# Gated recurrence and attention mixer with a product-key expert feed-forward layer

A Trainium2 kernel in Tile, and a series of changes to it. Each change is traced through the code, then its result is given.

Nine blocks of 128 tokens pass through `mixer` in three `GROUPS`, each group with its own freshly opened pools in `mp`; TensorE forms each projection from three float32r products of high and low halves, and ScalarE, VectorE and GpSimd do the elementwise work. The query-key scores of every block and head are stored in `s_d`, and `select(b)` later loads them, takes the best sixteen experts per head and computes their weights. The closures of `select` and `build_g` mostly wait in the deque `fill` and are traced by `tick`, many of them between projections, so that their work runs beside the next group's mixer. Blocks in `DENSE` then go through all experts with a weight table in `G_d`, and blocks in `GATHER` fetch expert rows by indirect DMA. Waits are derived from the accesses to each tile, and a slot of a tag passes to its next tile when every access to the earlier one is done.

## The inputs

The reference program's inputs, by name, type and shape:

~~~text
x_prompt: float32 [1, 1024, 1024]
x_sample: float32 [8, 16, 1024]
cache_k: float32 [1, 8, 512, 16, 64]
cache_v: float32 [1, 8, 512, 16, 64]
state_conv: float32 [1, 8, 3, 1024]
state_lru: float32 [1, 8, 1024]
norm_mix: float32 [1, 1024]
w_in: float32 [1, 1024, 7168]
rel_table: float32 [1, 16, 257]
conv_w: float32 [1, 4, 1024]
conv_b: float32 [1, 1024]
lru_wr: float32 [1, 16, 64, 64]
lru_br: float32 [1, 1024]
lru_wi: float32 [1, 16, 64, 64]
lru_bi: float32 [1, 1024]
lru_lambda: float32 [1, 1024]
w_branch_attn: float32 [1, 1024, 1024]
w_branch_lru: float32 [1, 1024, 1024]
w_out: float32 [1, 1024, 1024]
norm_ffn: float32 [1, 1024]
peer_wq: float32 [1, 1024, 2048]
peer_keys1: float32 [1, 8, 128, 128]
peer_keys2: float32 [1, 8, 128, 128]
peer_u: float32 [1, 16384, 1024]
peer_v: float32 [1, 16384, 1024]
norm_final: float32 [1024]
~~~

## The kernel

This version passes the check below. Parts that the changes do not touch are left out, as marked.

~~~python
from collections import deque
from contextlib import ExitStack
import numpy as np
import concourse.bass as bass
import concourse.tile as tile
from concourse import mybir
from concourse._compat import with_exitstack
F32 = mybir.dt.float32
U32 = mybir.dt.uint32
I32 = mybir.dt.int32
U16 = mybir.dt.uint16
F32R = mybir.dt.float32r
F16 = mybir.dt.float16
BF16 = mybir.dt.bfloat16
ACTF = mybir.ActivationFunctionType
ALU = mybir.AluOpType
AX = mybir.AxisListType
D = 1024
KT = 8
NPB = 8
SB = 8
NB = 9
TT = NB * 128
NH = 16
EPS = 1e-6
NEG = -1e30
LOW = -3e38
GELU_A = 0.044715
GELU_C = 0.7978845608028654
CQ, CK, CV, CX, CG, CGA, CGR = (8 * i for i in range(7))
GROUPS = ((0, 1, SB), (2, 3, 4), (5, 6, 7))
DENSE = (SB, 1, 3, 4)
GATHER = (0, 2, 5, 6, 7)
ROW_BUFS = 6
RAW_BUFS = 4
S_BUFS = (9, 8, 8)
SELECT = ((0, 1, SB), (2, 3, 4), (5, 6, 7))
RATE = (0, 1.0, 1.0)
FIRST = 2.0
LO_DVE = (1, 9999, 9999, 3)
ECH = 4
def r32(ap):
    return ap.bitcast(F32R)
@with_exitstack
def kernel_body(ctx, tc, a):
    nc = tc.nc
    V, S, P, T = nc.vector, nc.scalar, nc.gpsimd, nc.tensor
    const = ctx.enter_context(tc.tile_pool(name="const", bufs=1))
    w_p = ctx.enter_context(tc.tile_pool(name="w", bufs=2))
    g_p = ctx.enter_context(tc.tile_pool(name="g", bufs=ROW_BUFS))
    res_p = ctx.enter_context(tc.tile_pool(name="res", bufs=1))
    sel_p = ctx.enter_context(tc.tile_pool(name="sel", bufs=1))
    tk = ctx.enter_context(tc.tile_pool(name="tk", bufs=1))
    sm_p = ctx.enter_context(tc.tile_pool(name="sm", bufs=4))
    dr_p = ctx.enter_context(tc.tile_pool(name="dr", bufs=1, space=bass.MemoryType.DRAM))
    ps_p = ctx.enter_context(tc.tile_pool(name="ps_p", bufs=2, space=bass.MemoryType.PSUM))
    ps_s = ctx.enter_context(tc.tile_pool(name="ps_s", bufs=3, space=bass.MemoryType.PSUM))
    ident = const.tile([128, 128], F32, name="ident")
    nc.sync.dma_start(ident, a["ident"])
    par = const.tile([128, 9, 8], F32, name="par")
    nc.sync.dma_start(par, a["par"])
    (CW0, CW1, CW2, CW3, C_B, B_R, B_I, LAM, GAIN) = range(9)
    far = const.tile([128, 16], F32, name="far")
    nc.sync.dma_start(far, a["far_p"])
    nfar = const.tile([128, 16], F32, name="nfar")
    V.tensor_scalar(nfar, far, -1.0, None, op0=ALU.mult)
    far_s = const.tile([128, 2], F32, name="far_s")
    nc.sync.dma_start(far_s, a["far_s"])
    iota = const.tile([128, 128], F16, name="iota")
    P.iota(iota, pattern=[[1, 128]], base=0, channel_multiplier=0, allow_small_or_imprecise_dtypes=True)
    xr_last = const.tile([128, 8, 3], F32, name="xr_last")
    h_last = const.tile([128, 8], F32, name="h_last")
    V.memset(xr_last, 0.0)
    V.memset(h_last, 0.0)
    st_conv = const.tile([128, 8, 8, 3], F32, name="st_conv")
    nc.sync.dma_start(st_conv, a["st_conv"])
    st_lru = const.tile([128, 8, 8], F32, name="st_lru")
    nc.sync.dma_start(st_lru, a["st_lru"])
    conv_s = const.tile([128, 8, 8, 3], F32, name="conv_s")
    rms = const.tile([128, NB], F32, name="rms")
    lru_s = const.tile([128, 8, 8], F32, name="lru_s")
    hb = const.tile([128, 2, 8], F32, name="hb")
    V.tensor_scalar(hb, par[:, B_R:B_I + 1, :], 0.5, None, op0=ALU.mult)
    sp = const.tile([128, 8], F32, name="sp")
    t0 = const.tile([128, 8], F32, name="sp0")
    t1 = const.tile([128, 8], F32, name="sp1")
    t2 = const.tile([128, 8], F32, name="sp2")
    lam = par[:, LAM, :]
    V.tensor_scalar(t0, lam, -1.0, None, op0=ALU.mult)
    V.tensor_tensor(t1, lam, t0, op=ALU.min)
    S.activation(t1, t1, ACTF.Exp)
    V.tensor_scalar(t2, t1, 2.0, None, op0=ALU.add)
    V.reciprocal(t2, t2)
    V.tensor_tensor(t1, t1, t2, op=ALU.mult)
    V.tensor_tensor(t2, t1, t1, op=ALU.mult)
    V.memset(sp, 1.0 / 17.0)
    for n in (15, 13, 11, 9, 7, 5, 3, 1):
        V.tensor_tensor(sp, sp, t2, op=ALU.mult)
        V.tensor_scalar(sp, sp, 1.0 / n, None, op0=ALU.add)
    V.scalar_tensor_tensor(sp, t1, 2.0, sp, op0=ALU.mult, op1=ALU.mult)
    V.scalar_tensor_tensor(sp, t0, 0.0, sp, op0=ALU.max, op1=ALU.add)
    sp4 = const.tile([128, 8], F32, name="sp4")
    V.tensor_scalar(sp4, sp, 4.0, None, op0=ALU.mult)
    sp4n = const.tile([128, 8], F32, name="sp4n")
    V.tensor_scalar(sp4n, sp, -4.0, None, op0=ALU.mult)
    xt_d = {b: dr_p.tile([128, D], F32, name=f"xt_d{b}") for b in range(NB)}
    s_d = {b: dr_p.tile([8, 128, 2, 128], F32, name=f"s_d{b}") for b in range(NB)}
    e_d = {b: dr_p.tile([128, 128], I32, name=f"e_d{b}") for b in GATHER}
    g_d = {b: dr_p.tile([128, 128], F32, name=f"g_d{b}") for b in GATHER}
    tab_d = {b: dr_p.tile([128, 4, 128], F32, name=f"tab_d{b}") for b in DENSE}
    x2_d = {b: dr_p.tile([128, D], F32, name=f"x2_d{b}") for b in range(NB)}
    def rstd_of(ss, q_="", r=None):
        m = sm_p.tile([128, 1], F32, name="rs_m" + q_)
        V.tensor_scalar(m, ss, 1.0 / D, EPS, op0=ALU.mult, op1=ALU.add)
        if r is None:
            r = sm_p.tile([128, 1], F32, name="rs_r" + q_)
        S.activation(r, m, ACTF.Sqrt)
        V.reciprocal(r, r)
        q = sm_p.tile([128, 1], F32, name="rs_q" + q_)
        V.tensor_tensor(q, r, r, op=ALU.mult)
        V.tensor_tensor(q, q, m, op=ALU.mult)
        V.tensor_scalar(q, q, -0.5, 1.5, op0=ALU.mult, op1=ALU.add)
        V.tensor_tensor(r, r, q, op=ALU.mult)
        return r
    def ssq(x, junk, q_=""):
        ss = sm_p.tile([128, 1], F32, name="ss" + q_)
        S.activation(junk, x, ACTF.Square, accum_out=ss)
        return ss
    def split(hi, lo, src, eng):
        S.copy(r32(hi), src)
        eng.tensor_tensor(r32(lo), src, hi, op=ALU.subtract)
    nw = [0]
    phase = [0]
    def load_split(src, hi=None, lo=None, shape=(128, KT, 128)):
        raw = w_p.tile(list(shape), F32, name="raw", tag="raw", bufs=RAW_BUFS)
        nc.sync.dma_start(raw, src)
        if hi is None:
            hi = w_p.tile(list(shape), F32, name="hi", tag="hi")
            lo = w_p.tile(list(shape), F32, name="lo", tag="lo")
        nw[0] += 1
        split(hi, lo, raw, V if nw[0] % LO_DVE[phase[0]] == 0 else P)
        return hi, lo
    def mm3(out, l, r, first, last):
        (lh, ll), (rh, rl) = l, r
        T.matmul(out, r32(lh), r32(rh), start=first, stop=False)
        T.matmul(out, r32(lh), r32(rl), start=False, stop=False)
        T.matmul(out, r32(ll), r32(rh), start=False, stop=last)
    def proj(src, x, Tn):
        hi, lo = load_split(src)
        ps = ps_p.tile([128, Tn], F32, name="pp", tag="pp")
        for k in range(KT):
            mm3(ps, (hi[:, k, :], lo[:, k, :]), (x[:, 0, k, 0:Tn], x[:, 1, k, 0:Tn]), k == 0, k == KT - 1)
        return ps
    def transpose_in(x, dst, c0):
        pt = ps_s.tile([128, 8, 128], F32, name="tr", tag="S")
        for k in range(8):
            T.transpose(pt[:, k, :], x[:, k * 128:(k + 1) * 128], ident)
        split(dst[:, 0, :, c0:c0 + 128], dst[:, 1, :, c0:c0 + 128], pt, V)
    fill = deque()
    def tick(n=1):
        for _ in range(n):
            if fill:
                fill.popleft()()
    def mixer(mp, blocks, t0, rate, after):
        nb = len(blocks)
        Tn = nb * 128
        pb = [b for b in blocks if b < NPB]
        Tp = len(pb) * 128
        samp = SB in blocks
        due = [0.0, 0]
        def scr(shape, name, dt=F32):
            return mp["s"].tile(shape, dt, name=name, tag="s")
        def pair(name):
            return mp["big"].tile([128, 2, KT, Tn], F32, name=name, tag="big")
        def pj(src, x):
            ps = proj(src, x, Tn)
            due[0] += FIRST if rate and due[1] < 15 else rate
            while due[0] >= 1.0:
                due[0] -= 1.0
                due[1] += 1
                tick()
            return ps
        xn = pair("xn")
        gain = w_p.tile([128, D], F32, name="gain", tag="raw", bufs=RAW_BUFS)
        nc.sync.dma_start(gain, a["norm_mix"].to_broadcast([128, D]))
        for i, b in enumerate(blocks):
            x = w_p.tile([128, D], F32, name="x", tag="hi")
            nc.sync.dma_start(x, a["x"][b])
            xs = w_p.tile([128, D], F32, name="xs", tag="lo")
            r = rstd_of(ssq(x, xs))
            V.scalar_tensor_tensor(xs, x, r, gain, op0=ALU.mult, op1=ALU.mult)
            transpose_in(xs, xn, i * 128)
        ol = pair("ol")
        def lru_in(c):
            ps = pj(a["w_in"][CX + c], xn)
            bd = mp["b"].tile([128, 2, 128], F32, name="bd")
            nc.sync.dma_start(bd, a["lru_bd"][c])
            xr = scr([128, 3 + Tn], "xr")
            xc = scr([128, Tn], "xc")
            V.tensor_copy(xr[:, 0:3], xr_last[:, c, :])
            S.copy(xr[:, 3:3 + Tp], ps[:, 0:Tp])
            if samp:
                xq = sm_p.tile([128, 8, 19], F32, name="xq", bufs=1)
                V.tensor_copy(xq[:, :, 0:3], st_conv[:, c])
                S.copy(xq[:, :, 3:19], ps[:, Tp:Tn].rearrange("p (s t) -> p s t", s=8))
            V.tensor_copy(xr_last[:, c, :], xr[:, Tp:Tp + 3])
            S.activation(xc[:, 0:Tp], xr[:, 0:Tp], ACTF.Identity, scale=par[:, CW0, c:c + 1],
                         bias=par[:, C_B, c:c + 1])
            for i in range(1, 4):
                V.scalar_tensor_tensor(xc[:, 0:Tp], xr[:, i:i + Tp], par[:, CW0 + i, c:c + 1], xc[:, 0:Tp],
                                       op0=ALU.mult, op1=ALU.add)
            if samp:
                V.tensor_copy(conv_s[:, c], xq[:, :, 16:19])
                xcs = xc[:, Tp:Tn].rearrange("p (s t) -> p s t", s=8)
                V.tensor_scalar(xcs, xq[:, :, 0:16], par[:, CW0, c:c + 1], par[:, C_B, c:c + 1],
                                op0=ALU.mult, op1=ALU.add)
                for i in range(1, 4):
                    V.scalar_tensor_tensor(xcs, xq[:, :, i:i + 16], par[:, CW0 + i, c:c + 1], xcs,
                                           op0=ALU.mult, op1=ALU.add)
            return bd, xc
        def lru_gelu(c):
            ps = pj(a["w_in"][CG + c], xn)
            gb = mp["b"].tile([128, Tn], F32, name="gb", tag="qs", bufs=1)
            S.copy(gb, ps)
            q = scr([128, Tn], "gq")
            S.activation(q, gb, ACTF.Square)
            V.tensor_scalar(q, q, GELU_A, 1.0, op0=ALU.mult, op1=ALU.add)
            P.tensor_tensor(q, q, gb, op=ALU.mult)
            S.activation(q, q, ACTF.Tanh, scale=GELU_C)
            V.scalar_tensor_tensor(gb, q, 1.0, gb, op0=ALU.add, op1=ALU.mult)
            return gb
        def lru_gates(c, bd, xc, gb):
            pr = ps_p.tile([128, Tn], F32, name="pp", tag="pp")
            T.matmul(pr, bd[:, 0, :], xc, start=True, stop=True)
            tr = scr([128, Tn], "tr")
            S.activation(tr, pr, ACTF.Tanh, scale=0.5, bias=hb[:, 0, c:c + 1])
            pi = ps_p.tile([128, Tn], F32, name="pp", tag="pp")
# ... lines 238 to 252 left out
            if samp:
                bs = xc[:, Tp:Tn].rearrange("p (s t) -> p s t", s=8)[:, :, 0:1]
                as_ = av[:, Tp:Tn].rearrange("p (s t) -> p s t", s=8)[:, :, 0:1]
                ah = sm_p.tile([128, 8, 1], F32, name="ah")
# ... lines 257 to 270 left out
        mr_d = dr_p.tile([KT, 128, Tn], F32, name=f"mr_d{blocks[0]}")
        def gate(col):
            pg = pj(a["w_in"][col], xn)
            tg = scr([128, Tn], "tg")
            S.activation(tg, pg, ACTF.Tanh, scale=0.5)
            return tg
# ... lines 277 to 287 left out
        q_d = dr_p.tile([8, 128, 128], F32, name="q_d") if samp else None
        def softmax(s, n, bias, near):
# ... lines 290 to 294 left out
            mx = sm_p.tile([128, 1], F32, name="mx")
            V.tensor_reduce(out=mx, in_=sv, axis=AX.XY if n > 512 else AX.X, op=ALU.max, negate=True)
            p = scr([128, n], "p")
            sm = sm_p.tile([128, 1], F32, name="sum")
            S.activation(p.rearrange("p (a c) -> p a c", a=2) if n > 512 else p, sv, ACTF.Exp, bias=mx,
                         accum_out=sm)
            V.reciprocal(sm, sm)
            S.activation(p, p, ACTF.Copy, scale=sm)
            return p
        def turn(s, p, n):
            pT = scr([128, n // 128, 128], "pT")
            nk = n // 128
            for m in range(2 if nk > 4 else 1):
                n0, n1 = 4 * m, min(4 * m + 4, nk)
                for k in range(n0, n1):
                    T.transpose(s[:, m, (k - n0) * 128:(k - n0 + 1) * 128], p[:, k * 128:(k + 1) * 128], ident)
                S.copy(pT[:, n0:n1, :].rearrange("p k q -> p (k q)"), s[:, m, 0:(n1 - n0) * 128])
            return pT
        def qkv(hp, st):
            c0 = nprev * 128
            def q_():
                pq = pj(a["w_in"][CQ + hp], xn)
                st["q"] = qT = scr([128, Tn], "qT")
                S.activation(qT, pq, ACTF.Copy, scale=0.125)
                if samp:
                    nc.scalar.dma_start(q_d[hp], qT[:, Tp:Tn])
                st["b"] = bias = mp["b"].tile([128, 2, 256], F32, name="bias")
                nc.sync.dma_start(bias, a["bias_p"][2 * hp:2 * hp + 2].rearrange("h p c -> p h c"))
                for e in range(2):
                    S.activation(bias[:, e, :], bias[:, e, :], ACTF.Identity,
                                 bias=nfar[:, 2 * hp + e:2 * hp + e + 1])
            def store(dst, src, order):
                for i, b in enumerate(blocks):
                    if i == 0 or b != blocks[i - 1] + 1:
                        n = 1
                        while i + n < nb and blocks[i + n] == b + n:
                            n += 1
                        nc.scalar.dma_start(dst(b, n).rearrange(order), src[:, nprev + i:nprev + i + n, :])
            def k_():
                st["k"] = kT = mp["kv"].tile([128, nprev + nb, 128], F32, name="kT")
                if nprev:
                    nc.sync.dma_start(kT[:, 0:nprev, :],
                                      a["k_all"][w0:w0 + nprev, hp].rearrange("b c t -> c b t"))
                pk = pj(a["w_in"][CK + hp], xn)
                S.copy(kT.rearrange("p b t -> p (b t)")[:, c0:c0 + Tn], pk)
                store(lambda b, n: a["k_all"][b:b + n, hp], kT, "b c t -> c b t")
            def v_():
                st["v"] = vv = mp["kv"].tile([128, nprev + nb, 128], F32, name="vv")
                if nprev:
                    nc.sync.dma_start(vv[:, 0:nprev, :],
                                      a["v_all"][w0:w0 + nprev, :, hp, :].rearrange("b t c -> t b c"))
                pv = pj(a["w_in"][CV + hp], xn)
                vT = scr([128, Tn], "vT")
                S.copy(vT, pv)
                pt = ps_p.tile([128, 4, 128], F32, name="tr", tag="pp")
                for i in range(nb):
                    T.transpose(pt[:, i, :], vT[:, i * 128:(i + 1) * 128], ident)
                S.copy(vv[:, nprev:nprev + nb, :], pt[:, 0:nb, :])
                store(lambda b, n: a["v_all"][b:b + n, :, hp, :], vv, "b t c -> t b c")
            return [q_, k_, v_]
        po_of = {}
        def prompt_unit(hp, st, i, b, e):
# ... lines 357 to 362 left out
            def first():
                s = ps_s.tile([128, 2, 512], F32, name="S", tag="S")
                nh = 320 if n > 512 else n
                kf = st["k"].rearrange("p b t -> p (b t)")
                for m in range(n // nh):
                    T.matmul(s[:, m, 0:nh], st["q"][r0:r0 + 64, i * 128:(i + 1) * 128],
                             kf[r0:r0 + 64, ko + m * nh:ko + (m + 1) * nh], start=True, stop=True)
                if b >= 4:
                    V.memset(s[64:128, 0, 0:64], NEG)
                return s, softmax(s, n, st["b"][:, e, 256 - near:256], near)
            def second(pT):
                if e == 0:
                    po_of[hp, i] = ps_p.tile([128, 128], F32, name="pp", tag="pp")
                po = po_of[hp, i]
                for k in range(nk):
                    T.matmul(po[r0:r0 + 64, :], st["v"][:, kb0 - w0 + k, r0:r0 + 64], pT[:, k, :],
                             start=(k == 0), stop=(k == nk - 1))
                if e == 1:
                    c1 = slice(i * 128, (i + 1) * 128)
                    split(oa[:, 0, hp, c1], oa[:, 1, hp, c1], po, V)
            return first, lambda s, p: turn(s, p, n), second
        held = {}
        def sample_unit(hg, sq):
            def load():
                if sq == 0:
                    held["k"] = mp["b"].tile([128, 4, 128], F32, name="kns", tag="kns", bufs=1)
                    nc.sync.dma_start(held["k"], a["k_all"][SB, hg * 4:hg * 4 + 4].rearrange("h c t -> c h t"))
                    held["v"] = mp["b"].tile([128, 4, 128], F32, name="vns", tag="vns", bufs=1)
                    nc.sync.dma_start(held["v"], a["v_all"][SB, :, hg * 4:hg * 4 + 4, :])
                    held["q"] = mp["b"].tile([128, 4, 128], F32, name="qs", tag="qs", bufs=1)
                    nc.sync.dma_start(held["q"], q_d[hg * 4:hg * 4 + 4].rearrange("h c t -> c h t"))
                    held["b"] = mp["b"].tile([128, 128], F32, name="bs1", tag="bs1", bufs=1)
                    nc.sync.dma_start(held["b"], a["bias_s1"][hg])
            def first():
                load()
                vns["v"] = held["v"]
                qbd = mp["b"].tile([128, 4, 32], F32, name="qbd")
# ... lines 400 to 403 left out
                bs = mp["b"].tile([128, 256], F32, name="bs")
# ... lines 405 to 407 left out
                s = ps_s.tile([128, 2, 512], F32, name="S", tag="S")
                for i in range(4):
                    r = slice(32 * i, 32 * i + 32)
                    ck = mp["c"].tile([128, 512], F32, name="ck", tag="c")
# ... lines 412 to 417 left out
            def second(pT):
                po = ps_p.tile([128, 128], F32, name="pp", tag="pp")
                for i in range(4):
                    cv = mp["c"].tile([128, 4, 128], F32, name="cv", tag="c")
# ... lines 422 to 428 left out
                pt = ps_p.tile([128, 4, 2, 16], F32, name="tr", tag="pp")
# ... lines 430 to 437 left out
        def step(unit, between=()):
            old = late.popleft() if len(late) > 1 or unit is None else None
            if old:
                pT = old[0][1](*old[1])
            if unit:
                late.append((unit, unit[0]()))
            for f in between:
                f()
            if old:
                old[0][2](pT)
        tg_d = dr_p.tile([KT, 128, Tn], F32, name=f"tg_d{blocks[0]}")
        def gate_a(c):
            def go():
                nc.sync.dma_start(tg_d[c], gate(CGA + c))
            return go
# ... lines 453 to 465 left out
        if samp:
            for sq in range(8):
                step(sample_unit(1, sq), [gate_a(sq)] if sq >= 2 else ())
        while late:
            step(None)
        mg = pair("mg")
        for c in range(KT):
# ... lines 473 to 482 left out
        for c in range(KT):
            pm = pj(a["w_o"][c], mg)
            x2c = (mp["c"].tile([128, Tn], F32, name="x2c", tag="c") if c < 4 else
                   mp["kv"].tile([128, Tn], F32, name="x2c", tag=("kT", "vv")[c % 2]))
            x2T.append(x2c)
            xT = scr([128, Tn], "xT")
            nc.sync.dma_start(xT, a["xT"][c, :, t0:t0 + Tn])
            V.scalar_tensor_tensor(x2c, pm, 0.5, xT, op0=ALU.mult, op1=ALU.add)
            gc = par[:, GAIN, c:c + 1]
            S.activation(r32(xt2[:, 0, c, :]), x2c, ACTF.Copy, scale=gc)
            V.scalar_tensor_tensor(r32(xt2[:, 1, c, :]), x2c, gc, xt2[:, 0, c, :], op0=ALU.mult, op1=ALU.subtract)
        def tokens(i):
            b = blocks[i]
            pt = ps_s.tile([128, 8, 128], F32, name="tr", tag="S")
            for k in range(8):
                T.transpose(pt[:, k, :], x2T[k][:, i * 128:(i + 1) * 128], ident)
            hs = []
            ss = sm_p.tile([128, 2], F32, name="ss2")
            for m in range(2):
                x2 = scr([128, 512], "x2")
                S.copy(x2, pt[:, 4 * m:4 * m + 4, :].rearrange("p k t -> p (k t)"))
                nc.scalar.dma_start(x2_d[b][:, m * 512:m * 512 + 512], x2)
                sq = scr([128, 512], "sq")
                S.activation(sq, x2, ACTF.Square, accum_out=ss[:, m:m + 1])
                hs.append((x2, sq))
            V.tensor_tensor(ss[:, 0:1], ss[:, 0:1], ss[:, 1:2], op=ALU.add)
            r = rstd_of(ss[:, 0:1], "", rms[:, b:b + 1])
            for m, (x2, xt) in enumerate(hs):
                V.scalar_tensor_tensor(xt, x2, r, gain[:, m * 512:m * 512 + 512], op0=ALU.mult, op1=ALU.mult)
                nc.scalar.dma_start(xt_d[b][:, m * 512:m * 512 + 512], xt)
        def wq(h):
            keys = mp["b"].tile([128, 2, 128], F32, name="keys", tag="bd")
            nc.sync.dma_start(keys, a["keysT"][h])
            qs = []
            for hf in range(2):
                pq = pj(a["wq"][2 * h + hf], xt2)
                q = scr([128, Tn], "pq")
                S.copy(q, pq)
                qs.append(q)
            return keys, qs
        def scores(h, keys, qs):
            for i, b in enumerate(blocks):
                if i % 2 == 0:
                    tag = ("bias", "kns", "bias", "vns")[(2 * h + i // 2) % 4]
                    so = mp["b"].tile([128, 2, 2, 128], F32, name="so", tag=tag, bufs=2 if tag == "bias" else 1)
                sc = ps_p.tile([128, 2, 128], F32, name="pp", tag="pp")
                for hf in range(2):
                    T.matmul(sc[:, hf, :], qs[hf][:, i * 128:(i + 1) * 128], keys[:, hf, :], start=True, stop=True)
                S.copy(so[:, i % 2], sc)
                nc.scalar.dma_start(s_d[b][h], so[:, i % 2])
        gain = w_p.tile([128, D], F32, name="gain", tag="raw", bufs=RAW_BUFS)
        nc.sync.dma_start(gain, a["norm_ffn"].to_broadcast([128, D]))
        prev = wq(0)
        for h in range(8):
            nxt = wq(h + 1) if h < 7 else None
            if h < nb:
                tokens(h)
            scores(h, *prev)
            if h in after:
                after[h]()
            prev = nxt
    def select(b):
        st = {}
        def head(h):
            def go():
                if h == 0:
                    st["v"] = tk.tile([128, 2, 8, 16], F32, name="val")
                    st["i"] = tk.tile([128, 2, 8, 16], U16, name="idx")
                sc = tk.tile([128, 2, 128], F32, name="sc", bufs=2)
                nc.sync.dma_start(sc, s_d[b][h])
                for hf in range(2):
                    v, ix = st["v"][:, hf], st["i"][:, hf]
                    V.max(v[:, h, 0:8], sc[:, hf, :])
                    V.max_index(ix[:, h, 0:8], v[:, h, 0:8], sc[:, hf, :])
                    V.match_replace(sc[:, hf, :], v[:, h, 0:8], sc[:, hf, :], LOW)
                    V.max(v[:, h, 8:16], sc[:, hf, :])
                    V.max_index(ix[:, h, 8:16], v[:, h, 8:16], sc[:, hf, :])
            return go
        def candidates():
            val = st["v"].rearrange("p f h k -> p (f h k)")
            V.tensor_scalar(val, val, rms[:, b:b + 1], None, op0=ALU.mult)
            v1, v2 = st["v"][:, 0], st["v"][:, 1]
            st["c"] = cand = tk.tile([128, 8, 64], F32, name="cand")
            for dst, a0, na, nbb in ((0, 0, 1, 16), (16, 1, 3, 8), (40, 4, 4, 4), (56, 8, 8, 1)):
                V.tensor_tensor(
                    cand[:, :, dst:dst + na * nbb].rearrange("p h (a b) -> p h a b", a=na),
                    v1[:, :, a0:a0 + na].unsqueeze(3).to_broadcast([128, 8, na, nbb]),
                    v2[:, :, 0:nbb].unsqueeze(2).to_broadcast([128, 8, na, nbb]), op=ALU.add)
            st["ts"] = tk.tile([128, 8, 16], F32, name="ts")
            st["tp"] = tk.tile([128, 8, 16], U32, name="tp")
        def pick(h0):
            def go():
                ts, tp, cand = st["ts"], st["tp"], st["c"]
                for h in range(h0, h0 + 4):
                    V.max(ts[:, h, 0:8], cand[:, h, :])
                    V.max_index(tp[:, h, 0:8], ts[:, h, 0:8], cand[:, h, :])
                    V.match_replace(cand[:, h, :], ts[:, h, 0:8], cand[:, h, :], LOW)
                    V.max(ts[:, h, 8:16], cand[:, h, :])
                    V.max_index(tp[:, h, 8:16], ts[:, h, 8:16], cand[:, h, :])
            return go
        def ranks():
            tpf = st["tp"].rearrange("p h k -> p (h k)")
            pf = tk.tile([128, 128], F32, name="pf")
            V.tensor_copy(pf, tpf)
            m1 = tk.tile([128, 128], F32, name="m1")
            m2 = tk.tile([128, 128], F32, name="m2")
            m3 = tk.tile([128, 128], F32, name="m3")
            V.tensor_scalar(m1, pf, 16.0, None, op0=ALU.is_ge)
            V.tensor_scalar(m2, pf, 40.0, None, op0=ALU.is_ge)
            V.tensor_scalar(m3, pf, 56.0, None, op0=ALU.is_ge)
            st["ra"] = ra = tk.tile([128, 128], F32, name="ra")
            st["rb"] = rb = tk.tile([128, 128], F32, name="rb", tag="pf")
            sh = tk.tile([128, 128], U32, name="sh")
            tf = tk.tile([128, 128], F32, name="tf")
            def comb(out, c0, c1, c2, c3):
                V.tensor_scalar(tf, m1, float(c1), float(c0), op0=ALU.mult, op1=ALU.add)
                V.scalar_tensor_tensor(tf, m2, float(c2), tf, op0=ALU.mult, op1=ALU.add)
                V.scalar_tensor_tensor(out, m3, float(c3), tf, op0=ALU.mult, op1=ALU.add)
# ... lines 601 to 607 left out
        def lookup(hf):
            def go():
                rk = st["ra"] if hf == 0 else st["rb"]
                xf = tk.tile([128, 8, 16], F32, name=f"xf{hf}", tag=f"m{1 + 2 * hf}")
                V.tensor_copy(xf, st["i"][:, hf])
                st["e", hf] = res = tk.tile([128, 8, 16], F32, name=f"i{hf}", tag=("m2", "tf")[hf])
                for q in range(2):
                    oh = tk.tile([128, 4, 16, 16], BF16, name="oh", tag="cand")
# ... lines 616 to 622 left out
        def weights():
            ts = st["ts"]
            ii = [st["e", hf].rearrange("p h k -> p (h k)") for hf in range(2)]
            g = tk.tile([128, 8, 16], F32, name="gd", tag="pf")
            V.tensor_tensor(g, ts, ts[:, :, 0:1].to_broadcast([128, 8, 16]), op=ALU.subtract)
            S.activation(g, g, ACTF.Exp)
            sm = tk.tile([128, 8], F32, name="gs")
# ... lines 630 to 635 left out
            else:
                ei = tk.tile([128, 128], I32, name="ei", tag="ra")
# ... lines 638 to 640 left out
        def tables(ii, gf):
            pt = ps_p.tile([128, 4, 128], F32, name="tr", tag="pp")
            for n, src in enumerate((ii[0], ii[1], gf)):
                T.transpose(pt[:, n, :], src, ident)
            tab = tk.tile([128, 4, 128], F32, name="tab", tag="cand")
            S.copy(tab[:, 0:2, :], pt[:, 0:2, :])
            gh = tk.tile([128, 128], F16, name="gh")
# ... lines 648 to 651 left out
            rc = tk.tile([128, 128], F32, name="rc", tag="m1")
# ... lines 653 to 657 left out
    def finish(b, x2, tmp, q_=""):
        r = rstd_of(ssq(x2, tmp, q_), q_)
        nc.sync.dma_start(tmp, a["norm_final"].to_broadcast([128, D]))
        V.scalar_tensor_tensor(x2, x2, r, tmp, op0=ALU.mult, op1=ALU.mult)
        nc.sync.dma_start(a["y"][b], x2)
    def gather_rows(table, ei, j):
        t = g_p.tile([128, D], F32, name="row", tag="g")
        P.indirect_dma_start(out=t, out_offset=None, in_=table,
                             in_offset=bass.IndirectOffsetOnAxis(ap=ei[:, j:j + 1], axis=0))
        return t
    def gather(b):
        ei = sel_p.tile([128, 128], I32, name="ei")
        nc.sync.dma_start(ei, e_d[b])
        hh = sel_p.tile([128, 128], F32, name="hh")
        xt = res_p.tile([128, D], F32, name="xt")
# ... lines 673 to 676 left out
        g = sel_p.tile([128, 128], F32, name="gw")
        nc.sync.dma_start(g, g_d[b])
        x2 = res_p.tile([128, D], F32, name="x2")
        nc.sync.dma_start(x2, x2_d[b])
        q = sel_p.tile([128, 128], F32, name="q")
# ... lines 682 to 684 left out
        else:
            V.tensor_tensor(q, hh, hh, op=ALU.mult)
            V.tensor_scalar(q, q, GELU_A, 1.0, op0=ALU.mult, op1=ALU.add)
            V.tensor_tensor(q, q, hh, op=ALU.mult)
            S.activation(q, q, ACTF.Tanh, scale=GELU_C)
            V.scalar_tensor_tensor(q, q, 1.0, hh, op0=ALU.add, op1=ALU.mult)
            V.scalar_tensor_tensor(q, q, 0.5, g, op0=ALU.mult, op1=ALU.mult)
# ... lines 692 to 694 left out
        tmp = g_p.tile([128, D], F32, name="yf", tag="g")
        finish(b, x2, tmp, "g")
    peer_v = a["peer_v"].rearrange("e p d -> (e p) d")
    NCH = 4 * len(DENSE)
    G_d = dr_p.tile([NCH, 128, 128, 32], F32, name="G_d")
    def build_g(gp, b):
        n0 = 4 * DENSE.index(b)
        st = {}
        def part(c, t4):
            def go():
                if c == 0 and t4 == 0:
                    st["t"] = gp["st"].tile([128, 4, 128], F32, name="tab")
                    nc.sync.dma_start(st["t"], tab_d[b])
                if t4 == 0:
                    st["s"] = gp["st"].tile([128, 128, 32], F32, name="st")
                tab, sg = st["t"], st["s"]
                oh = gp["oh"].tile([128, 4, 3, 128], F16, name="oh1")
                t = c * 32 + t4 * 4
                V.tensor_tensor(oh[:, :, 0, :], iota.unsqueeze(1).to_broadcast([128, 4, 128]),
                                tab[:, 1, t:t + 4].unsqueeze(2).to_broadcast([128, 4, 128]), op=ALU.is_equal)
                for j in range(4):
                    t = c * 32 + t4 * 4 + j
                    V.tensor_scalar(oh[:, j, 1, :], iota, tab[:, 0, t:t + 1], tab[:, 2, t:t + 1],
                                    op0=ALU.is_equal, op1=ALU.mult)
                    S.activation(oh[:, j, 2, :], oh[:, j, 1, :], ACTF.Copy, scale=tab[:, 3, t:t + 1])
                later.append(lambda: products(c, t4, oh, sg))
                if len(later) > 1:
                    later.popleft()()
            return go
        def products(c, t4, oh, sg):
            pg = ps_p.tile([128, 4, 128], F32, name="pg", tag="pp")
            for j in range(4):
                for n in range(2):
                    T.matmul(pg[:, j, :], oh[:, j, 0, :], oh[:, j, 1 + n, :], start=(n == 0), stop=(n == 1))
            S.activation(sg[:, :, t4 * 4:t4 * 4 + 4].rearrange("p i t -> p t i"), pg, ACTF.Copy,
                         scale=2.0 ** -14)
            if t4 == 7:
                nc.sync.dma_start(G_d[n0 + c], sg)
        later = deque()
        return [part(c, t4) for c in range(4) for t4 in range(8)] + [lambda: later.popleft()()]
    def dense(dp):
        nd = len(DENSE)
        Td = nd * 128
        xt2 = dp["x"].tile([128, 2, KT, Td], F32, name="xd")
        accs = []
        for i, b in enumerate(DENSE):
            x = w_p.tile([128, D], F32, name="xt", tag="lo")
            nc.sync.dma_start(x, xt_d[b])
            transpose_in(x, xt2, i * 128)
            acc = dp["x"].tile([128, D], F32, name=f"acc{i}")
            nc.sync.dma_start(acc, x2_d[b])
            accs.append(acc)
        def u_phase(e, gt):
            tick(2)
            ps = ps_p.tile([128, Td], F32, name="pp", tag="pp")
# ... lines 750 to 752 left out
            wh = dp["w"].tile([128, Td], F32, name="wh")
            wl = dp["w"].tile([128, Td], F32, name="wl")
            w = dp["w"].tile([128, Td], F32, name="wf", bufs=1)
# ... lines 756 to 760 left out
        def load_v(e):
            vh = dp["v"].tile([128, D], F32, name="vh")
            vl = dp["v"].tile([128, D], F32, name="vl")
            return load_split(a["peer_v"][e], vh, vl, (128, D))
        def load_g(c):
            gt = dp["g"].tile([128, NCH, ECH, 32], F32, name="gt")
            nc.sync.dma_start(gt, G_d[:, :, c * ECH:(c + 1) * ECH, :].rearrange("n p i t -> p n i t"))
            return gt
        kept = [ps_s.tile([128, 2, 512], F32, name="S", tag="S") for _ in range(2)]
        def v_phase(c, ws, vs):
            for i in (2, 0, 3, 1):
                held = i < len(kept)
                po = kept[i] if held else ps_s.tile([128, 2, 512], F32, name="S", tag="S")
                c1 = slice(i * 128, i * 128 + 128)
                for n, ((wh, wl), (vh, vl)) in enumerate(zip(ws, vs)):
                    for q, (l, r) in enumerate(((wh, vh), (wh, vl), (wl, vh))):
                        for m in range(2):
                            T.matmul(po[:, m, :], r32(l[:, c1]), r32(r[:, m * 512:m * 512 + 512]),
                                     start=(n == 0 and q == 0 and (c == 0 or not held)),
                                     stop=(n == ECH - 1 and q == 2 and (c == nch - 1 or not held)))
                if not held or c == nch - 1:
                    V.tensor_tensor(accs[i], accs[i], po.rearrange("p m c -> p (m c)"), op=ALU.add)
        nch = 128 // ECH
        gt = load_g(0)
        ws, vs = [u_phase(0, gt)], [load_v(0)]
        for c in range(nch):
            for e in range(c * ECH + 1, (c + 1) * ECH):
                ws.append(u_phase(e, gt))
                vs.append(load_v(e))
            nxt = []
            if c + 1 < nch:
# ... lines 792 to 794 left out
            ws = nxt
            vs = [load_v((c + 1) * ECH)] if nxt else []
        for i, b in enumerate(DENSE):
            out = w_p.tile([128, D], F32, name="yo", tag="hi")
            finish(b, accs[i], out)
    es_g = ExitStack()
    gp = {}
    late = []
    for n, blocks in enumerate(GROUPS):
        phase[0] = n
        if n:
            if not gp:
                gp["st"] = es_g.enter_context(tc.tile_pool(name="st", bufs=1, side="right", reuse_waits="tile"))
                gp["oh"] = es_g.enter_context(tc.tile_pool(name="oh", bufs=2, side="right", reuse_waits="tile"))
            for b in GROUPS[n - 1]:
                if b in DENSE:
                    fill.extend(build_g(gp, b))
        with ExitStack() as es:
            mp = {}
            for nm, bufs in (("big", 2), ("s", S_BUFS[n]), ("kv", 2), ("b", 2), ("c", 5 if SB in blocks else 4)):
                mp[nm] = es.enter_context(tc.tile_pool(name=f"{nm}{n}", bufs=bufs, reuse_waits="tile"))
            if n == 2 and DENSE[3] in blocks:
                late = select(DENSE[3])
            mixer(mp, blocks, sum(len(g) for g in GROUPS[:n]) * 128, RATE[n], dict(enumerate(late[:8])))
        if late:
            fill.extendleft(late[:7:-1])
            fill.extend(build_g(gp, DENSE[3]))
        tick(10 ** 6)
        for b in SELECT[n]:
            fill.extend(select(b))
    es_g.close()
    with ExitStack() as es:
        dp = {nm: es.enter_context(tc.tile_pool(name=f"d{nm}", bufs=bufs, reuse_waits="tile"))
              for nm, bufs in (("x", 1), ("w", ECH + 1), ("v", ECH), ("g", 2))}
        phase[0] = 3
        dense(dp)
    for b in GATHER:
        gather(b)
    nc.sync.dma_start(a["conv_p"], xr_last)
# ... lines 834 to 836 left out
def layout(inp):
    f = np.float32
    inp = {k: np.asarray(v) for k, v in inp.items()}
    def wt(w):
        n = w.shape[1] // 128
        return np.ascontiguousarray(w.reshape(8, 128, n, 128).transpose(2, 1, 0, 3))
    def pc(v):
        return v.reshape(8, 128).T
    d = {}
    d["x"] = np.concatenate([inp["x_prompt"].reshape(8, 128, D), inp["x_sample"].reshape(1, 128, D)])
    order = [b for g in GROUPS for b in g]
    d["xT"] = np.ascontiguousarray(d["x"][order].reshape(TT, 8, 128).transpose(1, 2, 0))
    d["ident"] = np.eye(128, dtype=f)
# ... lines 850 to 901 left out
_OUTS = {
# ... lines 903 to 905 left out
def kernel(**inputs):
# ... lines 907 to 910 left out
    aps = {k: nc.dram_tensor(k, v.shape, mybir.dt.from_np(v.dtype), kind="ExternalInput").ap()
           for k, v in arrays.items()}
    for k, s in _OUTS.items():
        aps[k] = nc.dram_tensor(k, s, F32, kind="ExternalOutput").ap()
# ... lines 915 to 921 left out
    def rows(m, lo, hi, shape):
        return c(m[lo:hi]).reshape(shape)
# ... lines 924 to 933 left out
~~~

## The check

Each version is built for the chip and then run in the instruction-level simulator with its race detector on. The run must end, and the outputs must be finite and agree with the reference within bounds. A version can fail by a data race (a PSUM bank conflict among them), a semaphore race, a deadlock, NaN or inf, wrong values, a read of memory that it has not written, or a refusal by the build. The simulator fills memory that was never written with NaN and refuses most reads of bytes that still belong to an earlier tile. Tile gives a tile its slot at its first write; tiles of one tag take their slots in the order in which the code first writes them, while other ready work may be reordered; a deadlock over slots is found when the kernel is built.

## Change 1, to the kernel above

~~~diff
--- before.py
+++ after.py
@@ -523,8 +523,7 @@
         def scores(h, keys, qs):
             for i, b in enumerate(blocks):
                 if i % 2 == 0:
-                    tag = ("bias", "kns", "bias", "vns")[(2 * h + i // 2) % 4]
-                    so = mp["b"].tile([128, 2, 2, 128], F32, name="so", tag=tag, bufs=2 if tag == "bias" else 1)
+                    so = mp["b"].tile([128, 2, 2, 128], F32, name="so", tag=("kns", "vns")[i // 2], bufs=1)
                 sc = ps_p.tile([128, 2, 128], F32, name="pp", tag="pp")
                 for hf in range(2):
                     T.matmul(sc[:, hf, :], qs[hf][:, i * 128:(i + 1) * 128], keys[:, hf, :], start=True, stop=True)
~~~

The change places the score tile `so` always under tag `kns` or `vns`, chosen by `i // 2`, instead of rotating it over `bias`, `kns` and `vns`. Two things are to be checked: whether the last readers of `held["k"]` and `held["v"]` come before the first `so` written in those slots, and whether each reused `so` waits for the DMAs that store it into `s_d`.

`held["k"]` and `held["v"]` are made in `load()` under tags `kns` and `vns`, one slot each, with 4 × 128 fp32 or 2 KiB per partition, which is also the size of `so`. `load()` runs inside a sample unit's `first`, and in the printed lines only `step` calls a unit's parts. The loop `while late: step(None)` empties `late` before `mg = pair("mg")`, so every use of both tiles is traced before `scores` makes its first `so`. The slots pass on after those uses.

With three blocks a head makes two `so` tiles. Blocks i = 0 and 1 fill both halves of the one in `kns`; i = 2 fills one half of the one in `vns`, whose other half is never read. Each filled half has one writer, `S.copy(so[:, i % 2], sc)`, and one reader, `nc.scalar.dma_start(s_d[b][h], so[:, i % 2])`.

The next head's copy therefore waits for two DMAs in `kns` and one in `vns`. They stand earlier on the same ACT stream and depend on nothing behind that copy, so the single slots cannot close a circle.

Verdict: it passes the check.

Result: the version passed the check.

## Change 2, on top of change 1

This one passes the check and is taken as given; some later changes start from it.

~~~diff
--- before.py
+++ after.py
@@ -29,15 +29,14 @@
 GELU_C = 0.7978845608028654
 CQ, CK, CV, CX, CG, CGA, CGR = (8 * i for i in range(7))
 GROUPS = ((0, 1, SB), (2, 3, 4), (5, 6, 7))
-DENSE = (SB, 1, 3, 4)
-GATHER = (0, 2, 5, 6, 7)
+DENSE = (SB, 3, 4, 7)
+GATHER = (0, 1, 2, 5, 6)
 ROW_BUFS = 6
 RAW_BUFS = 4
 S_BUFS = (9, 8, 8)
-SELECT = ((0, 1, SB), (2, 3, 4), (5, 6, 7))
-RATE = (0, 1.0, 1.0)
-FIRST = 2.0
-LO_DVE = (1, 9999, 9999, 3)
+SELECT = ((0, SB, 1), (3, 4, 2), (5, 6))
+RATE = (0, 1.0, 1.4)
+LO_DVE = (1, 3, 3, 3)
 ECH = 4
 def r32(ap):
     return ap.bitcast(F32R)
@@ -62,8 +61,6 @@
     (CW0, CW1, CW2, CW3, C_B, B_R, B_I, LAM, GAIN) = range(9)
     far = const.tile([128, 16], F32, name="far")
     nc.sync.dma_start(far, a["far_p"])
-    nfar = const.tile([128, 16], F32, name="nfar")
-    V.tensor_scalar(nfar, far, -1.0, None, op0=ALU.mult)
     far_s = const.tile([128, 2], F32, name="far_s")
     nc.sync.dma_start(far_s, a["far_s"])
     iota = const.tile([128, 128], F16, name="iota")
@@ -77,7 +74,6 @@
     st_lru = const.tile([128, 8, 8], F32, name="st_lru")
     nc.sync.dma_start(st_lru, a["st_lru"])
     conv_s = const.tile([128, 8, 8, 3], F32, name="conv_s")
-    rms = const.tile([128, NB], F32, name="rms")
     lru_s = const.tile([128, 8, 8], F32, name="lru_s")
     hb = const.tile([128, 2, 8], F32, name="hb")
     V.tensor_scalar(hb, par[:, B_R:B_I + 1, :], 0.5, None, op0=ALU.mult)
@@ -167,17 +163,16 @@
         pb = [b for b in blocks if b < NPB]
         Tp = len(pb) * 128
         samp = SB in blocks
-        due = [0.0, 0]
+        due = [0.0]
         def scr(shape, name, dt=F32):
             return mp["s"].tile(shape, dt, name=name, tag="s")
         def pair(name):
             return mp["big"].tile([128, 2, KT, Tn], F32, name=name, tag="big")
         def pj(src, x):
             ps = proj(src, x, Tn)
-            due[0] += FIRST if rate and due[1] < 15 else rate
+            due[0] += rate
             while due[0] >= 1.0:
                 due[0] -= 1.0
-                due[1] += 1
                 tick()
             return ps
         xn = pair("xn")
@@ -204,8 +199,8 @@
                 V.tensor_copy(xq[:, :, 0:3], st_conv[:, c])
                 S.copy(xq[:, :, 3:19], ps[:, Tp:Tn].rearrange("p (s t) -> p s t", s=8))
             V.tensor_copy(xr_last[:, c, :], xr[:, Tp:Tp + 3])
-            S.activation(xc[:, 0:Tp], xr[:, 0:Tp], ACTF.Identity, scale=par[:, CW0, c:c + 1],
-                         bias=par[:, C_B, c:c + 1])
+            V.tensor_scalar(xc[:, 0:Tp], xr[:, 0:Tp], par[:, CW0, c:c + 1], par[:, C_B, c:c + 1],
+                            op0=ALU.mult, op1=ALU.add)
             for i in range(1, 4):
                 V.scalar_tensor_tensor(xc[:, 0:Tp], xr[:, i:i + Tp], par[:, CW0 + i, c:c + 1], xc[:, 0:Tp],
                                        op0=ALU.mult, op1=ALU.add)
@@ -321,8 +316,8 @@
                 st["b"] = bias = mp["b"].tile([128, 2, 256], F32, name="bias")
                 nc.sync.dma_start(bias, a["bias_p"][2 * hp:2 * hp + 2].rearrange("h p c -> p h c"))
                 for e in range(2):
-                    S.activation(bias[:, e, :], bias[:, e, :], ACTF.Identity,
-                                 bias=nfar[:, 2 * hp + e:2 * hp + e + 1])
+                    V.tensor_scalar(bias[:, e, :], bias[:, e, :], far[:, 2 * hp + e:2 * hp + e + 1], None,
+                                    op0=ALU.subtract)
             def store(dst, src, order):
                 for i, b in enumerate(blocks):
                     if i == 0 or b != blocks[i - 1] + 1:
@@ -491,6 +486,7 @@
             gc = par[:, GAIN, c:c + 1]
             S.activation(r32(xt2[:, 0, c, :]), x2c, ACTF.Copy, scale=gc)
             V.scalar_tensor_tensor(r32(xt2[:, 1, c, :]), x2c, gc, xt2[:, 0, c, :], op0=ALU.mult, op1=ALU.subtract)
+        rs = []
         def tokens(i):
             b = blocks[i]
             pt = ps_s.tile([128, 8, 128], F32, name="tr", tag="S")
@@ -506,7 +502,9 @@
                 S.activation(sq, x2, ACTF.Square, accum_out=ss[:, m:m + 1])
                 hs.append((x2, sq))
             V.tensor_tensor(ss[:, 0:1], ss[:, 0:1], ss[:, 1:2], op=ALU.add)
-            r = rstd_of(ss[:, 0:1], "", rms[:, b:b + 1])
+            r = mp["b"].tile([128, 1], F32, name=f"r{i}", bufs=1)
+            rstd_of(ss[:, 0:1], "", r)
+            rs.append(r)
             for m, (x2, xt) in enumerate(hs):
                 V.scalar_tensor_tensor(xt, x2, r, gain[:, m * 512:m * 512 + 512], op0=ALU.mult, op1=ALU.mult)
                 nc.scalar.dma_start(xt_d[b][:, m * 512:m * 512 + 512], xt)
@@ -527,15 +525,15 @@
                 sc = ps_p.tile([128, 2, 128], F32, name="pp", tag="pp")
                 for hf in range(2):
                     T.matmul(sc[:, hf, :], qs[hf][:, i * 128:(i + 1) * 128], keys[:, hf, :], start=True, stop=True)
-                S.copy(so[:, i % 2], sc)
+                S.activation(so[:, i % 2], sc, ACTF.Copy, scale=rs[i])
                 nc.scalar.dma_start(s_d[b][h], so[:, i % 2])
         gain = w_p.tile([128, D], F32, name="gain", tag="raw", bufs=RAW_BUFS)
         nc.sync.dma_start(gain, a["norm_ffn"].to_broadcast([128, D]))
         prev = wq(0)
+        for i in range(nb):
+            tokens(i)
         for h in range(8):
             nxt = wq(h + 1) if h < 7 else None
-            if h < nb:
-                tokens(h)
             scores(h, *prev)
             if h in after:
                 after[h]()
@@ -558,8 +556,6 @@
                     V.max_index(ix[:, h, 8:16], v[:, h, 8:16], sc[:, hf, :])
             return go
         def candidates():
-            val = st["v"].rearrange("p f h k -> p (f h k)")
-            V.tensor_scalar(val, val, rms[:, b:b + 1], None, op0=ALU.mult)
             v1, v2 = st["v"][:, 0], st["v"][:, 1]
             st["c"] = cand = tk.tile([128, 8, 64], F32, name="cand")
             for dst, a0, na, nbb in ((0, 0, 1, 16), (16, 1, 3, 8), (40, 4, 4, 4), (56, 8, 8, 1)):
@@ -708,11 +704,9 @@
                     st["s"] = gp["st"].tile([128, 128, 32], F32, name="st")
                 tab, sg = st["t"], st["s"]
                 oh = gp["oh"].tile([128, 4, 3, 128], F16, name="oh1")
-                t = c * 32 + t4 * 4
-                V.tensor_tensor(oh[:, :, 0, :], iota.unsqueeze(1).to_broadcast([128, 4, 128]),
-                                tab[:, 1, t:t + 4].unsqueeze(2).to_broadcast([128, 4, 128]), op=ALU.is_equal)
                 for j in range(4):
                     t = c * 32 + t4 * 4 + j
+                    P.tensor_scalar(oh[:, j, 0, :], iota, tab[:, 1, t:t + 1], None, op0=ALU.is_equal)
                     V.tensor_scalar(oh[:, j, 1, :], iota, tab[:, 0, t:t + 1], tab[:, 2, t:t + 1],
                                     op0=ALU.is_equal, op1=ALU.mult)
                     S.activation(oh[:, j, 2, :], oh[:, j, 1, :], ACTF.Copy, scale=tab[:, 3, t:t + 1])
~~~

## Change 3, on top of change 2

~~~diff
--- before.py
+++ after.py
@@ -28,14 +28,13 @@
 GELU_A = 0.044715
 GELU_C = 0.7978845608028654
 CQ, CK, CV, CX, CG, CGA, CGR = (8 * i for i in range(7))
-GROUPS = ((0, 1, SB), (2, 3, 4), (5, 6, 7))
-DENSE = (SB, 3, 4, 7)
+GROUPS = ((0, 1), (2, 3, 4, SB), (5, 6, 7))
+DENSE = (3, 4, SB, 7)
 GATHER = (0, 1, 2, 5, 6)
 ROW_BUFS = 6
 RAW_BUFS = 4
-S_BUFS = (9, 8, 8)
-SELECT = ((0, SB, 1), (3, 4, 2), (5, 6))
-RATE = (0, 1.0, 1.4)
+S_BUFS = (10, 8, 8)
+RATE = (0, 0.4, 1.9)
 LO_DVE = (1, 3, 3, 3)
 ECH = 4
 def r32(ap):
@@ -521,11 +520,12 @@
         def scores(h, keys, qs):
             for i, b in enumerate(blocks):
                 if i % 2 == 0:
-                    so = mp["b"].tile([128, 2, 2, 128], F32, name="so", tag=("kns", "vns")[i // 2], bufs=1)
+                    tag = ("bias", "kns", "bias", "vns")[(2 * h + i // 2) % 4]
+                    so = mp["b"].tile([128, 2, 2, 128], F32, name="so", tag=tag, bufs=2 if tag == "bias" else 1)
                 sc = ps_p.tile([128, 2, 128], F32, name="pp", tag="pp")
                 for hf in range(2):
                     T.matmul(sc[:, hf, :], qs[hf][:, i * 128:(i + 1) * 128], keys[:, hf, :], start=True, stop=True)
-                S.activation(so[:, i % 2], sc, ACTF.Copy, scale=rs[i])
+                S.copy(so[:, i % 2], sc)
                 nc.scalar.dma_start(s_d[b][h], so[:, i % 2])
         gain = w_p.tile([128, D], F32, name="gain", tag="raw", bufs=RAW_BUFS)
         nc.sync.dma_start(gain, a["norm_ffn"].to_broadcast([128, D]))
@@ -792,29 +792,26 @@
             finish(b, accs[i], out)
     es_g = ExitStack()
     gp = {}
-    late = []
     for n, blocks in enumerate(GROUPS):
         phase[0] = n
-        if n:
-            if not gp:
-                gp["st"] = es_g.enter_context(tc.tile_pool(name="st", bufs=1, side="right", reuse_waits="tile"))
-                gp["oh"] = es_g.enter_context(tc.tile_pool(name="oh", bufs=2, side="right", reuse_waits="tile"))
-            for b in GROUPS[n - 1]:
-                if b in DENSE:
-                    fill.extend(build_g(gp, b))
+        if n == 2:
+            gp["st"] = es_g.enter_context(tc.tile_pool(name="st", bufs=1, side="right", reuse_waits="tile"))
+            gp["oh"] = es_g.enter_context(tc.tile_pool(name="oh", bufs=2, side="right", reuse_waits="tile"))
+            for b in DENSE[0:3]:
+                fill.extend(build_g(gp, b))
         with ExitStack() as es:
             mp = {}
             for nm, bufs in (("big", 2), ("s", S_BUFS[n]), ("kv", 2), ("b", 2), ("c", 5 if SB in blocks else 4)):
                 mp[nm] = es.enter_context(tc.tile_pool(name=f"{nm}{n}", bufs=bufs, reuse_waits="tile"))
-            if n == 2 and DENSE[3] in blocks:
-                late = select(DENSE[3])
+            late = select(DENSE[3]) if n == 2 else []
             mixer(mp, blocks, sum(len(g) for g in GROUPS[:n]) * 128, RATE[n], dict(enumerate(late[:8])))
         if late:
             fill.extendleft(late[:7:-1])
             fill.extend(build_g(gp, DENSE[3]))
         tick(10 ** 6)
-        for b in SELECT[n]:
-            fill.extend(select(b))
+        for b in blocks:
+            if b != DENSE[3]:
+                fill.extend(select(b))
     es_g.close()
     with ExitStack() as es:
         dp = {nm: es.enter_context(tc.tile_pool(name=f"d{nm}", bufs=bufs, reuse_waits="tile"))
~~~

The change regroups the blocks with `SB` in the second group, derives the selects from `blocks`, rotates `so` over three tags, and copies `sc` with `S.copy`. Two things are to be checked: whether the values that `select` reads from `s_d` carry the token's `rstd_of` factor exactly once before `weights`, and whether the mixer pools suffice for four blocks including `SB`.

`xt2` holds `x2c` times `gc`, where `gc = par[:, GAIN, c:c + 1]`; no `rstd_of` factor is in it, nor in the queries that `wq` projects from it. In the version it starts from, `scale=rs[i]` in `scores` brings the factor in, and `candidates` no longer multiplies. Here `S.copy(so[:, i % 2], sc)` fills `so`, and through its DMA `s_d`, unscaled. The list `rs` is still filled, but no line of `scores`, `head` or `candidates` reads it, so the factor is applied zero times.

The group `(2, 3, 4, SB)` has Tn = 512. A `pp` tile is then 512 fp32, one PSUM bank, and `pt` in `v_` has exactly four places. Two `pq` tiles and four of one `tokens` call need six of the eight `s` slots. These pools suffice.

A positive factor per token leaves the order of scores alone, so the picked experts stay right. `weights` however takes `Exp` of `ts` minus its first entry, and those differences are off by 1/r. The expert weights, and through them `y`, are wrong.

Verdict: it gives wrong values.

Result: the version gave wrong values.

~~~text
output 0 (1, 1024, 1024): relative error 7.810e-02 (under 2e-2 is asked for); farthest at (0, 1000, 464): 1.272807002067566 for -2.571197986602783
output 1 (8, 16, 1024): relative error 5.903e-02 (under 2e-2 is asked for); farthest at (1, 11, 323): 1.3537334203720093 for -2.6712138652801514
output 2 (1, 1, 512, 16, 64): relative error 4.938e-07 (under 2e-2 is asked for); farthest at (0, 0, 357, 5, 57): -11.118300437927246 for -11.11831283569336
output 3 (1, 1, 512, 16, 64): relative error 4.928e-07 (under 2e-2 is asked for); farthest at (0, 0, 113, 2, 19): -7.76961088180542 for -7.769622802734375
output 4 (1, 1, 3, 1024): relative error 4.575e-07 (under 2e-2 is asked for); farthest at (0, 0, 0, 457): 8.021056175231934 for 8.021062850952148
[cut]
~~~

## Change 4, on top of change 2

~~~diff
--- before.py
+++ after.py
@@ -521,7 +521,8 @@
         def scores(h, keys, qs):
             for i, b in enumerate(blocks):
                 if i % 2 == 0:
-                    so = mp["b"].tile([128, 2, 2, 128], F32, name="so", tag=("kns", "vns")[i // 2], bufs=1)
+                    tag = ("bias", "kns", "bias", "vns")[(2 * h + i // 2) % 4]
+                    so = mp["b"].tile([128, 2, 2, 128], F32, name="so", tag=tag, bufs=2 if tag == "bias" else 1)
                 sc = ps_p.tile([128, 2, 128], F32, name="pp", tag="pp")
                 for hf in range(2):
                     T.matmul(sc[:, hf, :], qs[hf][:, i * 128:(i + 1) * 128], keys[:, hf, :], start=True, stop=True)
~~~

The change rotates the score tile `so` over the tags `bias`, `kns` and `vns` by head and block pair, where it alternated between `kns` and `vns`. Two things are to be checked: whether the attention readers of `bias`, `held["k"]` and `held["v"]` finish before `so` takes their slots, and whether each reused `so` waits for its DMAs into `s_d`.

`bias` is read by `softmax(s, n, st["b"][:, e, 256 - near:256], near)` in a prompt unit's `first`; `held["k"]` and `held["v"]` are made in a sample unit's `first`. `step` calls `unit[0]()` when it takes a unit in and the other two parts when it pops it, and `while late: step(None)` empties the deque before `mg`. All these readers are thus traced before any `so`, which is 2 KiB per partition like the tiles it follows, and the slot counts, two for `bias` and one for the others, match.

With three blocks `i // 2` is 0 or 1, so even heads use `bias` and `kns`, odd heads `bias` and `vns`. A `kns` or `vns` slot is wanted again two heads later, and a third `bias` tile needs one of the two before it released.

The release includes the DMAs into `s_d`: two for the first pair, one for i = 2. Each stands on the ACT stream before the `S.activation` that reuses the slot and needs nothing after it, so every wait ends.

Verdict: it passes the check.

Result: the version passed the check.

## Change 5, to the kernel above

~~~diff
--- before.py
+++ after.py
@@ -533,10 +533,10 @@
         gain = w_p.tile([128, D], F32, name="gain", tag="raw", bufs=RAW_BUFS)
         nc.sync.dma_start(gain, a["norm_ffn"].to_broadcast([128, D]))
         prev = wq(0)
+        for i in range(nb):
+            tokens(i)
         for h in range(8):
             nxt = wq(h + 1) if h < 7 else None
-            if h < nb:
-                tokens(h)
             scores(h, *prev)
             if h in after:
                 after[h]()
@@ -559,8 +559,6 @@
                     V.max_index(ix[:, h, 8:16], v[:, h, 8:16], sc[:, hf, :])
             return go
         def candidates():
-            val = st["v"].rearrange("p f h k -> p (f h k)")
-            V.tensor_scalar(val, val, rms[:, b:b + 1], None, op0=ALU.mult)
             v1, v2 = st["v"][:, 0], st["v"][:, 1]
             st["c"] = cand = tk.tile([128, 8, 64], F32, name="cand")
             for dst, a0, na, nbb in ((0, 0, 1, 16), (16, 1, 3, 8), (40, 4, 4, 4), (56, 8, 8, 1)):
~~~

The change runs every `tokens(i)` before the loop over heads, and removes from `candidates` the multiplication of `val` by `rms[:, b:b + 1]`. Two things are to be checked: whether `tokens` can obtain its `s` slots while the `qs` of `wq(0)` are held, and whether the scores that reach `weights` carry the token's `rstd_of` factor exactly once.

`wq(0)` leaves two `pq` tiles under tag `s`, and one `tokens(i)` takes four more, two `x2` and two `sq`. The groups have 9, 8 and 8 slots, so six fit. The following `tokens` call waits for tiles whose last accesses are the DMAs into `x2_d` and `xt_d` and `V.scalar_tensor_tensor(xt, x2, r, ...)`. None of these needs a query or a score, so the slots come free.

The queries are projected from `xt2`, which holds `x2c` times `gc`, the gain alone. `S.copy(so[:, i % 2], sc)` stores the products with `keys` unscaled. `tokens` puts the factor into `rms[:, b:b + 1]`, and the removed `V.tensor_scalar(val, val, rms[:, b:b + 1], ...)` was where it met the scores. The factor is now applied zero times.

It is positive for each token, so `V.max` still picks the same candidates. But `weights` takes `Exp` of `ts` minus `ts[:, :, 0:1]`, and these differences are off by 1/r. The sixteen weights of every head are wrong, and `y` for prompt and sample blocks is wrong with them.

Verdict: it gives wrong values.

Result: the version gave wrong values.

~~~text
output 0 (1, 1024, 1024): relative error 7.810e-02 (under 2e-2 is asked for); farthest at (0, 1000, 464): 1.2728043794631958 for -2.571197986602783
output 1 (8, 16, 1024): relative error 5.903e-02 (under 2e-2 is asked for); farthest at (1, 11, 323): 1.3537331819534302 for -2.6712138652801514
output 2 (1, 1, 512, 16, 64): relative error 4.938e-07 (under 2e-2 is asked for); farthest at (0, 0, 357, 5, 57): -11.118300437927246 for -11.11831283569336
output 3 (1, 1, 512, 16, 64): relative error 4.928e-07 (under 2e-2 is asked for); farthest at (0, 0, 113, 2, 19): -7.76961088180542 for -7.769622802734375
output 4 (1, 1, 3, 1024): relative error 4.575e-07 (under 2e-2 is asked for); farthest at (0, 0, 0, 457): 8.021056175231934 for 8.021062850952148
[cut]
~~~
